# A change to a kernel

A Trainium2 kernel in Tile for eight cores. Each change is traced through the code before it is run; then its result is given, and at the end why.

## The inputs

From the reference program:

~~~python
D_MODEL = 2048
BATCH = 1
SEQ = 256
DEPTH = 1
CHUNK = 64
HEAD_DIM = 128
N_MIX_HEADS = D_MODEL // HEAD_DIM
SB_HEADS = N_MIX_HEADS // 2
RET_HEADS = N_MIX_HEADS - SB_HEADS
SB_WIDTH = SB_HEADS * HEAD_DIM
RET_WIDTH = RET_HEADS * HEAD_DIM
MIX_WIDTH = SB_WIDTH + RET_WIDTH
IN_WIDTH = 3 * SB_WIDTH + 4 * RET_WIDTH
Q_BLOCK = 128
ROPE_THETA = 10000.0
PEER_HEADS = 8
PEER_KEYS = 128
PEER_EXPERTS = PEER_KEYS * PEER_KEYS
PEER_KEY_DIM = 256
PEER_HALF = PEER_KEY_DIM // 2
PEER_TOPK = 16
PEER_TOKEN_BLOCK = 128
LN_EPS = 1e-5
NORM_EPS = 1e-6
DEEPNORM_ALPHA = (2.0 * DEPTH) ** 0.25
DEEPNORM_BETA = (8.0 * DEPTH) ** -0.25
kernel_name = 'hybrid_sb_retention_peer_block'
_drawn_inputs = setup_float32
def setup_float32(seed: int = 0) -> dict:
    key = jax.random.key(0)
    ks = jax.random.split(key, 14)
    f32 = jnp.float32
    def nrm(k, shape, scale):
        return scale * jax.random.normal(k, shape, f32)
    return {
        'x': jax.random.normal(ks[0], (BATCH, SEQ, D_MODEL), f32),
        'w_in': nrm(ks[1], (DEPTH, D_MODEL, IN_WIDTH), D_MODEL ** -0.5),
        'sb_norm_w': 1.0 + nrm(ks[2], (DEPTH, SB_WIDTH), 0.02),
        'ret_norm_w': 1.0 + nrm(ks[3], (DEPTH, RET_WIDTH), 0.02),
        'w_out': nrm(ks[4], (DEPTH, MIX_WIDTH, D_MODEL), DEEPNORM_BETA * MIX_WIDTH ** -0.5),
        'ln1_w': 1.0 + nrm(ks[5], (DEPTH, D_MODEL), 0.02),
        'ln1_b': nrm(ks[6], (DEPTH, D_MODEL), 0.02),
        'w_pq': nrm(ks[7], (DEPTH, D_MODEL, PEER_HEADS * PEER_KEY_DIM), D_MODEL ** -0.5),
        'sub_keys': nrm(ks[8], (DEPTH, PEER_HEADS, 2, PEER_KEYS, PEER_HALF), PEER_HALF ** -0.5),
        'expert_u': nrm(ks[9], (DEPTH, PEER_EXPERTS, D_MODEL), D_MODEL ** -0.5),
        'expert_v': nrm(ks[10], (DEPTH, PEER_EXPERTS, D_MODEL), DEEPNORM_BETA),
        'ln2_w': 1.0 + nrm(ks[11], (DEPTH, D_MODEL), 0.02),
        'ln2_b': nrm(ks[12], (DEPTH, D_MODEL), 0.02),
    }
def setup_float32(seed=0):
    import zlib
    import numpy as np
    out = dict(_drawn_inputs(seed))
    spreads = {}
    factors = {'ret_norm_w': 3.145, 'ln2_w': 8.46, 'ln2_b': 8.457, 'sb_norm_w': 2.842}
    for name, (base, spread) in spreads.items():
        noise = np.random.default_rng([zlib.crc32(name.encode()), seed]).standard_normal(out[name].shape)
        drawn = base * np.exp(spread * noise) if base else spread * noise
        out[name] = __import__('jax').numpy.asarray(drawn.astype(out[name].dtype))
    for name, factor in factors.items():
        out[name] = (out[name] * factor).astype(out[name].dtype)
    return out
def setup_inputs():
    return {k: jnp.asarray(v).astype(jnp.bfloat16) for k, v in setup_float32(0).items()}
~~~

## The kernel

This version passes the check below.

~~~python
import math
from contextlib import ExitStack
import ml_dtypes
import numpy as np
import concourse.bass as bass
import concourse.tile as tile
from concourse import masks, mybir
BF = mybir.dt.bfloat16
F32 = mybir.dt.float32
U32 = mybir.dt.uint32
HF = mybir.dt.float16
ACT = mybir.ActivationFunctionType
OP = mybir.AluOpType
ALL = ("core_a", "core_b", "hbm")
GROUPS = [list(range(8))]
ALPHA = 2.0 ** 0.25
SCALE = 128.0 ** -0.5
LN_EPS = 1e-5
NORM_EPS = 1e-6
def input_shard_spec():
    return {
        "w_out": (None, None, ALL),
        "w_pq": (None, None, ALL),
        "sb_norm_w": (None, ALL),
        "ret_norm_w": (None, ALL),
        "ln1_w": (None, ALL),
        "ln1_b": (None, ALL),
        "sub_keys": (None, ALL, None, None, None),
        "expert_u": (None, ALL, None),
        "expert_v": (None, ALL, None),
    }
def _tables():
    inv = 10000.0 ** (-np.arange(0, 128, 2, dtype=np.float64) / 128)
    ang = np.arange(256)[None, :] * np.concatenate([inv, inv])[:, None]
    cs = np.concatenate([np.cos(ang), np.sin(ang)], 1)
    i = np.arange(256)
    dec = np.zeros((8, 128, 384))
    for h in range(8):
        lg = math.log1p(-(2.0 ** (-5.0 - h)))
        d = np.exp(lg * np.abs(i[:, None] - i[None, :])) * ((i[:, None] // 64) <= (i[None, :] // 64))
        dec[h, :, 0:256] = d[0:128]
        dec[h, :, 256:384] = d[128:256, 128:256]
    qs = np.ones((8, 128, 1))
    qs[1] = SCALE
    qs[5] = SCALE
    p = np.arange(128)
    tok = p // 8
    blk = (tok[:, None] == tok[None, :]) / 2048.0
    row = p % 8
    sel = (np.arange(8)[:, None] == row[None, :]).astype(np.float64)
    bf = ml_dtypes.bfloat16
    return cs.astype(bf), dec.reshape(1024, 384).astype(bf), qs.reshape(1024, 1).astype(np.float32), blk.astype(np.float32), sel.astype(bf)
def kernel(tc, ins, outs):
    nc = tc.nc
    pid = nc.partition_id()
    cs_d, dec_d, qs_d, blk_d, sel_d = (nc.inline_tensor(a, name=n) for a, n in zip(_tables(), ("cstab", "dectab", "qstab", "blktab", "seltab")))
    with ExitStack() as es:
        _build(tc, nc, pid, ins, outs, es, cs_d, dec_d, qs_d, blk_d, sel_d)
def _build(tc, nc, pid, ins, outs, es, cs_d, dec_d, qs_d, blk_d, sel_d):
    x = ins["x"][0]
    w_in = ins["w_in"][0].rearrange("(k p) c -> p k c", p=128)
    w_out = ins["w_out"][0].rearrange("(k p) c -> p k c", p=128)
    w_pq = ins["w_pq"][0].rearrange("(k p) c -> p k c", p=128)
    eu = ins["expert_u"][0].rearrange("(n p) d -> p n d", p=128)
    ev = ins["expert_v"][0].rearrange("(n p) d -> p n d", p=128)
    out = outs[0][0]
    V, S, G, P = nc.vector, nc.scalar, nc.gpsimd, nc.tensor
    C = es.enter_context(tc.sbuf_pool(name="consts", bufs=1))
    M = es.enter_context(tc.sbuf_pool(name="arena", bufs=1))
    PT = es.enter_context(tc.psum_pool(name="pt", bufs=2))
    PA = es.enter_context(tc.psum_pool(name="pa", bufs=6))
    def mm(o, l, r, start=False, stop=True):
        return P.matmul(o, lhsT=l, rhs=r, start=start, stop=stop, skip_group_check=True)
    def pa():
        return PA.tile([128, 512], F32, name="acc")
    def sync_after(ins_, other):
        tc.add_manual_dep(ins_.ins, other.ins.name, mybir.DependencyInfo(mybir.DependencyClass.Sync, mybir.DependencyReason.DATA), reason="gate")
    class Region:
        def __init__(self, lo, hi):
            self.cur, self.hi = lo * 1024, hi * 1024
        def tile(self, shape, dt, name):
            n = int(np.prod(shape[1:])) * (4 if dt in (F32, U32) else 2)
            n = (n + 31) // 32 * 32
            assert self.cur + n <= self.hi, (name, self.cur, n, self.hi)
            t_ = M.tile(shape, dt, name=name, offset=self.cur)
            self.cur += n
            return t_
    uT = C.tile([128, 16, 2048], BF, name="uT")
    x1T = C.tile([128, 8, 2, 256], HF, name="x1T")
    Gt = C.tile([128, 16, 256], BF, name="Gt")
    ident = C.tile([128, 128], BF, name="ident")
    identh = C.tile([128, 128], HF, name="identh")
    trineg = C.tile([128, 128], HF, name="trineg")
    negones = C.tile([128, 128], HF, name="negones")
    o128 = C.tile([128, 128], BF, name="o128")
    o2048 = C.tile([128, 1], BF, name="o2048")
    rot = C.tile([128, 128], BF, name="rot")
    negmask = C.tile([128, 128], BF, name="negmask")
    cen = C.tile([128, 128], BF, name="cen")
    iota2 = C.tile([128, 256], BF, name="iota2")
    cs = C.tile([128, 512], BF, name="cs")
    dec = C.tile([128, 384], BF, name="dec")
    qs = C.tile([128, 1], F32, name="qs")
    nw = C.tile([128, 8], BF, name="nw")
    skn = C.tile([128, 2, 128], BF, name="skn")
    skT = C.tile([128, 2, 128], BF, name="skT")
    w2r = C.tile([128, 2, 256], F32, name="w2r")
    xres = C.tile([128, 2, 256], BF, name="xres")
    epsn = C.tile([128, 1], F32, name="epsn")
    epsl = C.tile([128, 1], F32, name="epsl")
    ebase = C.tile([128, 1], F32, name="ebase")
    ones8 = C.tile([8, 128], F32, name="ones8")
    blk = C.tile([128, 128], F32, name="blk")
    sel = C.tile([8, 128], BF, name="sel")
    w2b = C.tile([8, 2, 256], BF, name="w2b")
    win = Region(0, 32).tile([128, 16, 1024], BF, "win")
    xs = Region(32, 40).tile([128, 2, 2048], BF, "xs")
    xT = Region(40, 48).tile([128, 16, 256], BF, "xT")
    wo = Region(48, 56).tile([128, 16, 256], BF, "wo")
    wp = Region(56, 64).tile([128, 16, 256], BF, "wp")
    uslot = [72, 104, 108] + [4 * i for i in range(8)] + [72] + [4 * i for i in range(4)]
    ust = [Region(o, o + 4) for o in uslot]
    masks.make_identity(nc, ident[:])
    V.tensor_copy(identh[:], ident[:])
    V.memset(epsn[:], NORM_EPS)
    V.memset(epsl[:], LN_EPS)
    V.memset(ebase[:], math.e)
    V.memset(ones8[:], 1.0)
    V.memset(o128[:], 1.0 / 128)
    V.memset(o2048[:], 1.0 / 2048)
    V.memset(negones[:], -1.0)
    V.tensor_scalar(cen[:], ident[:], -1.0 / 128, None, op0=OP.add)
    G.memset(trineg[:], -1.0)
    G.affine_select(out=trineg[:], in_=trineg[:], compare_op=OP.is_ge, fill=0.0, base=0, pattern=[[-1, 128]], channel_multiplier=1)
    G.memset(negmask[:], -30000.0)
    G.affine_select(out=negmask[:], in_=negmask[:], compare_op=OP.is_ge, fill=0.0, base=0, pattern=[[-1, 128]], channel_multiplier=1)
    G.memset(rot[:], 0.0)
    G.affine_select(out=rot[:], in_=rot[:], compare_op=OP.not_equal, fill=-1.0, base=-64, pattern=[[-1, 128]], channel_multiplier=1)
    G.affine_select(out=rot[:], in_=rot[:], compare_op=OP.not_equal, fill=1.0, base=64, pattern=[[-1, 128]], channel_multiplier=1)
    G.iota(iota2[:].rearrange("p (i b) -> p i b", b=2), pattern=[[1, 128], [0, 2]], base=0, channel_multiplier=0, allow_small_or_imprecise_dtypes=True)
    S.preload_act_table_set("natural_log_exp_and_others")
    ms = es.enter_context(tc.manual_schedule(engines={mybir.EngineType.PE, mybir.EngineType.Activation, mybir.EngineType.DVE, mybir.EngineType.SP}))
    mcol = ((pid + 6) % 7) * 1024
    xv = x.rearrange("(a p) d -> p a d", p=128)
    for what in ("x0", "w0", "x1", "w1", "w2", "x2", "w3", "w4", "x3", "w5", "w6", "w7"):
        q = int(what[1])
        if what[0] == "x":
            nc.sync.dma_start(out=xs[:, :, q * 512 : (q + 1) * 512], in_=xv[:, :, q * 512 : (q + 1) * 512])
        else:
            nc.sync.dma_start(out=win[:, 2 * q : 2 * q + 2, :], in_=w_in[:, 2 * q : 2 * q + 2, bass.ds(mcol, 1024)])
    nc.sync.dma_start(out=qs[:], in_=qs_d[bass.ds(pid * 128, 128), :])
    nc.sync.dma_start(out=cs[:], in_=cs_d[:, :])
    nc.sync.dma_start(out=dec[:], in_=dec_d[bass.ds(pid * 128, 128), :])
    nc.sync.dma_start(out=nw[:, 0:1], in_=ins["sb_norm_w"].rearrange("o p -> p o"))
    nc.sync.dma_start(out=nw[:, 1:2], in_=ins["ret_norm_w"].rearrange("o p -> p o"))
    nc.sync.dma_start(out=nw[:, 2:4], in_=ins["ln1_w"].rearrange("o (j p) -> p (o j)", p=128))
    nc.sync.dma_start(out=nw[:, 4:6], in_=ins["ln1_b"].rearrange("o (j p) -> p (o j)", p=128))
    us = [None] * 16
    bulk = []
    def load(o, i, after=None, depth=99):
        d = nc.sync.dma_start(out=o, in_=i)
        if after is not None:
            sync_after(d, after)
        if len(bulk) >= depth:
            sync_after(d, bulk[-depth])
        bulk.append(d)
    def load_u(i, **kw):
        us[i] = ust[i].tile([128, 2048], BF, f"us{i}")
        load(us[i][:], eu[:, i, :], **kw)
    for i in range(3):
        load_u(i)
    def evac(i, o, a):
        if i % 2 == 0:
            return V.tensor_copy(o, a)
        return S.copy(o, a)
    def warm(n):
        pt = PT.tile([128, 8, 128], BF, name="tr")
        for j in range(n):
            P.transpose(pt[:, j % 8, :], ident[:], ident[:])
    def x_chunk(c):
        pt = PT.tile([128, 4, 2, 128], BF, name="tr")
        for kk in range(4):
            for tt in range(2):
                k = c * 4 + kk
                P.transpose(pt[:, kk, tt, :], xs[:, tt, k * 128 : (k + 1) * 128], ident[:])
        evac(c, xT[:, c * 4 : c * 4 + 4, :], pt[:].rearrange("p k a t -> p k (a t)"))
    pp = [pa() for _ in range(4)]
    def proj(c):
        for k in range(4 * c, 4 * c + 4):
            for i in range(8):
                mm(pp[i // 2][:, (i % 2) * 256 : (i % 2 + 1) * 256], win[:, k, i * 128 : (i + 1) * 128], xT[:, k, :], start=(k == 0 and i % 2 == 0), stop=(k == 15))
    warm(28)
    x_chunk(0)
    x_chunk(1)
    proj(0)
    x_chunk(2)
    proj(1)
    x_chunk(3)
    proj(2)
    proj(3)
    Ap = Region(76, 104)
    Rp = Region(104, 115)
    Qp = Region(64, 72)
    snd = Ap.tile([128, 8, 256], BF, "snd")
    rcv = Ap.tile([128, 8, 256], BF, "rcv")
    for i in range(4):
        o = snd[:, 2 * i : 2 * i + 2, :]
        a = pp[i][:].rearrange("p (a t) -> p a t", a=2)
        if i % 2 == 0:
            V.tensor_scalar(o, a, qs[:, 0:1], None, op0=OP.mult)
        else:
            pe_ = S.activation(o, a, ACT.Copy, scale=qs[:, 0:1])
    def exch(dst, src, **kw):
        with tc.collective(replica_groups=GROUPS, shared_outs=[dst], sems=1) as cc:
            (r,) = cc.sems
            cc.remote_dma_broadcast_einops(dst, src, remote_sem=r, **kw)
            cc.wait_inc(r, 16, acquire=[dst])
    units = iter([(i, hb) for i in range(16) for hb in range(2)])
    def fill(n, eng=None):
        for _ in range(n):
            u = next(units, None)
            if u is None:
                return
            i, hb = u
            pt = PT.tile([128, 8, 128], BF, name="tr")
            for j in range(8):
                k = hb * 8 + j
                P.transpose(pt[:, j, :], us[i][:, k * 128 : (k + 1) * 128], ident[:])
            evac(hb if eng is None else eng, uT[:, hb * 8 : (hb + 1) * 8, i * 128 : (i + 1) * 128], pt[:])
    exch(rcv[:], snd[:], rearrange="R p S f -> S p R f")
    load_u(3, after=pe_)
    load(wo[:], w_out)
    load_u(4)
    load_u(5)
    fill(4)
    qT, kT, vT, rqT, rkT, rvT, rgT = (rcv[:, m + 1, :] for m in range(7))
    mxA = Region(64, 72)
    mixs = Ap.tile([128, 2, 256], HF, "mixs")
    z = pa()
    mm(z[:, 0:256], kT[:, 0:128], qT, start=True)
    mm(z[:, 256:384], kT[:, 128:256], qT[:, 128:256])
    mm(z[:, 0:128], ident[:], negmask[:])
    mm(z[:, 256:384], ident[:], negmask[:])
    pr = pa()
    rqk = rcv[:, 4:6, :]
    mm(pr[:], rot[:], rqk, start=True)
    pv = pa()
    for kt in range(2):
        mm(pv[:, kt * 128 : (kt + 1) * 128], vT[:, kt * 128 : (kt + 1) * 128], ident[:], start=(kt == 0))
    for kt in range(2):
        mm(pv[:, 256 + kt * 128 : 256 + (kt + 1) * 128], rvT[:, kt * 128 : (kt + 1) * 128], cen[:])
    ab = Ap.tile([128, 384], F32, "ab")
    gs = Ap.tile([128, 256], F32, "gs")
    S.activation(ab[:], z[:, 0:384], ACT.Abs)
    S.activation(ab[:], ab[:], ACT.Exp, scale=-1.0)
    S.activation(ab[:], ab[:], ACT.Ln, bias=1.0)
    S.activation(gs[:], rgT, ACT.Exp, scale=-1.0)
    S.activation(gs[:], gs[:], ACT.Ln, bias=1.0)
    S.activation(gs[:], gs[:], ACT.Exp, scale=-1.0)
    r1 = Ap.tile([128, 2, 256], F32, "r1")
    r2 = Ap.tile([128, 2, 256], F32, "r2")
    rr = Ap.tile([128, 2, 256], BF, "rr")
    V.tensor_tensor(r1[:], rqk, cs[:, 0:256].unsqueeze(1).to_broadcast([128, 2, 256]), op=OP.mult)
    V.tensor_tensor(r2[:], pr[:].rearrange("p (a t) -> p a t", a=2), cs[:, 256:512].unsqueeze(1).to_broadcast([128, 2, 256]), op=OP.mult)
    V.tensor_tensor(rr[:], r1[:], r2[:], op=OP.add)
    sp = Ap.tile([128, 384], HF, "sp")
    V.scalar_tensor_tensor(sp[:], z[:, 0:384], 0.0, ab[:], op0=OP.max, op1=OP.add)
    vv = Ap.tile([128, 512], BF, "vv")
    V.tensor_copy(vv[:], pv[:])
    ps = pa()
    mm(ps[:, 0:256], rr[:, 1, 0:128], rr[:, 0, :], start=True)
    mm(ps[:, 256:384], rr[:, 1, 128:256], rr[:, 0, 128:256])
    mm(z[:, 0:256], trineg[:], sp[:, 0:256])
    mm(z[:, 128:256], negones[:], sp[:, 256:384])
    mm(z[:, 256:384], trineg[:], sp[:, 256:384])
    aT = Ap.tile([128, 384], BF, "aT")
    S.activation(aT[:], z[:, 0:384], ACT.Exp)
    sT = Ap.tile([128, 384], BF, "sT")
    V.tensor_tensor(sT[:], ps[:, 0:384], dec[:], op=OP.mult)
    pso, pro = pa(), pa()
    mm(pro[:, 0:256], vv[:, 256:384], sT[:, 0:256], start=True)
    mm(pro[:, 128:256], vv[:, 384:512], sT[:, 256:384])
    mm(pso[:, 0:256], vv[:, 0:128], aT[:, 0:256], start=True)
    mm(pso[:, 128:256], vv[:, 128:256], aT[:, 256:384])
    sq = Ap.tile([128, 512], BF, "sq")
    S.activation(sq[:, 256:512], pro[:, 0:256], ACT.Square)
    S.activation(sq[:, 0:256], pso[:, 0:256], ACT.Square)
    V.tensor_tensor(gs[:], rgT, gs[:], op=OP.mult)
    V.scalar_tensor_tensor(gs[:], gs[:], nw[:, 1:2], pro[:, 0:256], op0=OP.mult, op1=OP.mult)
    pn = [pa(), pa()]
    rs = Ap.tile([128, 512], F32, "rs")
    mxr = mxA.tile([128, 8, 256], HF, "mxr")
    mxs = mxA.tile([128, 8, 256], HF, "mxs")
    with tc.collective(replica_groups=GROUPS, shared_outs=[mxr[:], mxs[:]], sems=2) as cc:
        for h, dst in ((1, mxr), (0, mxs)):
            c = slice(h * 256, (h + 1) * 256)
            mm(pn[h][:, 0:256], o128[:], sq[:, c], start=True)
            S.activation(rs[:, c], pn[h][:, 0:256], ACT.Ln, bias=epsn[:])
            g0 = S.activation(rs[:, c], rs[:, c], ACT.Exp, scale=-0.5)
            if h:
                V.tensor_tensor(mixs[:, 1, :], gs[:], rs[:, c], op=OP.mult)
            else:
                V.scalar_tensor_tensor(mixs[:, 0, :], pso[:, 0:256], nw[:, 0:1], rs[:, c], op0=OP.mult, op1=OP.mult)
            cc.remote_dma_broadcast_einops(dst[:], mixs[:, h, :], remote_sem=cc.sems[1 - h], repeat="R p f -> S p R f")
        cc.wait_inc(cc.sems[0], 16, acquire=[mxr[:]])
        cc.wait_inc(cc.sems[1], 16, acquire=[mxs[:]])
    load_u(6, after=g0)
    load_u(7)
    load(wp[:], w_pq)
    fill(4)
    Lp = Region(76, 96)
    y = Lp.tile([128, 2, 256], F32, "y")
    yb = Lp.tile([128, 2, 256], BF, "yb")
    ysq = Lp.tile([128, 2, 256], BF, "ysq")
    py = [pa(), pa()]
    for j in range(2):
        for k in range(8):
            mm(py[j][:, 0:256], wo[:, k + 8, j * 128 : (j + 1) * 128], mxr[:, k, :], start=(k == 0), stop=False)
    fill(2)
    for j in range(2):
        for k in range(8):
            mm(py[j][:, 0:256], wo[:, k, j * 128 : (j + 1) * 128], mxs[:, k, :], stop=(k == 7))
        V.scalar_tensor_tensor(y[:, j, :], xT[:, bass.ds(pid * 2 + j, 1), :].rearrange("p a t -> p (a t)"), ALPHA, py[j][:, 0:256], op0=OP.mult, op1=OP.add)
        S.activation(ysq[:, j, :], y[:, j, :], ACT.Square)
        V.tensor_copy(yb[:, j, :], y[:, j, :])
    pst = pa()
    for j in range(2):
        mm(pst[0:1, 0:256], o2048[:], yb[:, j, :], start=(j == 0), stop=(j == 1))
        mm(pst[0:1, 256:512], o2048[:], ysq[:, j, :], start=False, stop=(j == 1))
    st = Lp.tile([1, 512], F32, "st")
    g1 = V.tensor_copy(st[:, 0:256], pst[0:1, 0:256])
    S.copy(st[:, 256:512], pst[0:1, 256:512])
    sts = Lp.tile([8, 512], F32, "sts")
    exch(sts[:], st[:], repeat="R p f -> S (R p) f")
    for i in range(8, 11):
        load_u(i, after=g1 if i == 8 else None)
    nc.sync.dma_start(out=skn[:], in_=ins["sub_keys"][0, 0].rearrange("c k d -> k c d"))
    for a, nm in enumerate(("ln2_w", "ln2_b")):
        nc.sync.dma_start(out=w2b[:, a, :], in_=ins[nm][0].rearrange("(q f) -> q f", q=8))
    nc.sync.dma_start(out=blk[:], in_=blk_d[:, :])
    nc.sync.dma_start(out=sel[:], in_=sel_d[:, :])
    fill(2, 1)
    pst2 = pa()
    mm(pst2[:, 0:256], ones8[:], sts[:, 0:256], start=True)
    mm(pst2[:, 256:512], ones8[:], sts[:, 256:512])
    fill(2, 1)
    m2 = Lp.tile([128, 256], F32, "m2")
    S.activation(m2[:], pst2[:, 0:256], ACT.Square)
    V.tensor_tensor(y[:], y[:], pst2[:, 0:256].unsqueeze(1).to_broadcast([128, 2, 256]), op=OP.subtract)
    V.tensor_tensor(m2[:], pst2[:, 256:512], m2[:], op=OP.subtract)
    S.activation(m2[:], m2[:], ACT.Ln, bias=epsl[:])
    S.activation(m2[:], m2[:], ACT.Exp, scale=-0.5)
    nwf = Lp.tile([128, 2], F32, "nwf")
    S.copy(nwf[:], nw[:, 4:6])
    x1m = Lp.tile([128, 2, 256], HF, "x1m")
    x1a = Lp.tile([128, 2, 256], BF, "x1a")
    for j in range(2):
        g2 = V.scalar_tensor_tensor(y[:, j, :], y[:, j, :], nw[:, 2 + j : 3 + j], m2[:], op0=OP.mult, op1=OP.mult)
        if j == 0:
            S.activation(x1m[:, j, :], y[:, j, :], ACT.Identity, bias=nwf[:, j : j + 1])
        else:
            V.tensor_scalar(x1m[:, j, :], y[:, j, :], nw[:, 4 + j : 5 + j], None, op0=OP.add)
    exch(x1T[:].rearrange("p r a t -> p r (a t)"), x1m[:].rearrange("p a t -> p (a t)"), repeat="R p f -> S p R f")
    for i in range(11, 16):
        load_u(i, after=g2 if i == 11 else None)
    for j in range(2):
        V.tensor_scalar(x1a[:, j, :], y[:, j, :], nw[:, 4 + j : 5 + j], ALPHA, op0=OP.add, op1=OP.mult)
    prs = PT.tile([128, 2, 2, 128], BF, name="tr")
    for tt in range(2):
        for j in range(2):
            P.transpose(prs[:, tt, j, :], x1a[:, j, tt * 128 : (tt + 1) * 128], ident[:])
    x1n = Lp.tile([128, 2, 256], BF, "x1n")
    S.copy(x1n[:], prs[:].rearrange("p a b c -> p a (b c)"))
    for tt in range(2):
        exch(xres[:, tt, :], x1n[:, tt, :], rearrange="R (S t) f -> S (t R) f")
    pk = PT.tile([128, 2, 128], BF, name="tr")
    for c in range(2):
        P.transpose(pk[:, c, :], skn[:, c, :], ident[:])
    V.tensor_copy(skT[:], pk[:])
    pw2 = pa()
    mm(pw2[:], sel[:], w2b[:].rearrange("p a f -> p (a f)"), start=True)
    S.copy(w2r[:].rearrange("p a f -> p (a f)"), pw2[:])
    fill(4)
    pq = [pa(), pa()]
    qh = Qp.tile([128, 2, 256], BF, "qh")
    ql = Qp.tile([128, 2, 256], BF, "ql")
    psc = [pa(), pa()]
    def q_mm(j, ks):
        for k in ks:
            mm(pq[j][:, 0:256], wp[:, k, j * 128 : (j + 1) * 128], x1T[:, k // 2, k % 2, :], start=(k == 0), stop=(k == 15))
    def q_split(j):
        S.copy(qh[:, j, :], pq[j][:, 0:256])
        V.tensor_tensor(ql[:, j, :], pq[j][:, 0:256], qh[:, j, :], op=OP.subtract)
    def scores(c):
        for tt in range(2):
            for i, s_ in enumerate((qh, ql)):
                mm(psc[c][:, tt * 128 : (tt + 1) * 128], s_[:, c, tt * 128 : (tt + 1) * 128], skT[:, c, :], start=(tt == 0 and i == 0), stop=(i == 1))
    q_mm(0, range(16))
    q_split(0)
    q_mm(1, range(8))
    scores(0)
    q_mm(1, range(8, 16))
    q_split(1)
    def u_tile(i):
        ph = pa()
        for k in range(16):
            mm(ph[:, 0:256], uT[:, k, i * 128 : (i + 1) * 128], x1T[:, k // 2, k % 2, :], start=(k == 0), stop=(k == 15))
        gel.append(S.activation(Gt[:, i, :], ph[:, 0:256], ACT.Gelu))
        if i >= 3:
            load(vt[i - 3][:], ev[:, i - 3, :], after=gel[i - 2])
    gel, vt = [], []
    for i in range(16):
        vt.append(M.tile([128, 2048], BF, name=f"v{i}", offset=4096 * i))
    s1 = Qp.tile([128, 2, 2, 128], F32, "s1")
    S.preload_act_table_set("gelu_and_others")
    v16 = Rp.tile([128, 2, 2, 16], F32, "v16")
    i16 = Rp.tile([128, 2, 2, 16], U32, "i16")
    cand = Rp.tile([128, 2, 16, 16], F32, "cand")
    cand2 = Rp.tile([128, 2, 256], F32, "cand2")
    best = Rp.tile([128, 2, 16], F32, "best")
    pos = Rp.tile([128, 2, 16], U32, "pos")
    abu = Rp.tile([128, 2, 2, 16], U32, "abu")
    abf = Rp.tile([128, 2, 2, 16], BF, "abf")
    i16f = Rp.tile([128, 2, 2, 16], BF, "i16f")
    eq = Rp.tile([128, 2, 2, 16, 16], BF, "eq")
    gex = Rp.tile([128, 2, 16], F32, "gex")
    gsum = Rp.tile([128, 2, 2], F32, "gsum")
    pick = Rp.tile([128, 2, 3, 16], BF, "pick")
    fill(2, 1)
    scores(1)
    iota16 = iota2[:, 0:32].rearrange("p (a b) -> p a b", b=2)[:, :, 0]
    for c in range(2):
        sc = [psc[c][:, tt * 128 : (tt + 1) * 128] for tt in range(2)]
        for tt in range(2):
            V.max(v16[:, tt, c, 0:8], sc[tt])
        for tt in range(2):
            V.match_replace(s1[:, tt, c, :], v16[:, tt, c, 0:8], sc[tt], imm_value=-3e38)
            V.max_index(i16[:, tt, c, 0:8], v16[:, tt, c, 0:8], sc[tt])
        for tt in range(2):
            V.max(v16[:, tt, c, 8:16], s1[:, tt, c, :])
        for tt in range(2):
            V.max_index(i16[:, tt, c, 8:16], v16[:, tt, c, 8:16], s1[:, tt, c, :])
    cf = [cand[:, tt].rearrange("p a b -> p (a b)") for tt in range(2)]
    for tt in range(2):
        V.tensor_tensor(cand[:, tt], v16[:, tt, 0, :].unsqueeze(2).to_broadcast([128, 16, 16]), v16[:, tt, 1, :].unsqueeze(1).to_broadcast([128, 16, 16]), op=OP.add)
    V.tensor_copy(i16f[:], i16[:])
    for tt in range(2):
        V.max(best[:, tt, 0:8], cf[tt])
    for tt in range(2):
        V.match_replace(cand2[:, tt, :], best[:, tt, 0:8], cf[tt], imm_value=-3e38)
    for tt in range(2):
        V.max(best[:, tt, 8:16], cand2[:, tt, :])
    for tt in range(2):
        V.tensor_scalar(gex[:, tt, :], best[:, tt, :], best[:, tt, 0:1], None, op0=OP.subtract)
        G.tensor_tensor(gex[:, tt, :], ebase[:].to_broadcast([128, 16]), gex[:, tt, :], op=OP.pow)
    for tt in range(2):
        V.max_index(pos[:, tt, 0:8], best[:, tt, 0:8], cf[tt])
        V.max_index(pos[:, tt, 8:16], best[:, tt, 8:16], cand2[:, tt, :])
    V.tensor_scalar(abu[:, :, 0, :], pos[:], 4, None, op0=OP.logical_shift_right)
    V.tensor_scalar(abu[:, :, 1, :], pos[:], 15, None, op0=OP.bitwise_and)
    V.tensor_copy(abf[:], abu[:])
    for tt in range(2):
        V.tensor_tensor(eq[:, tt], abf[:, tt].unsqueeze(3).to_broadcast([128, 2, 16, 16]), iota16.unsqueeze(1).unsqueeze(1).to_broadcast([128, 2, 16, 16]), op=OP.is_equal)
    for tt in range(2):
        V.tensor_tensor(eq[:, tt], eq[:, tt], i16f[:, tt].unsqueeze(2).to_broadcast([128, 2, 16, 16]), op=OP.mult)
    with nc.allow_low_precision("indices below 128 are exact"):
        for tt in range(2):
            V.tensor_reduce(pick[:, tt, 0:2, :], eq[:, tt], axis=mybir.AxisListType.X, op=OP.add)
    V.tensor_reduce(gsum[:, :, 0:1], gex[:], axis=mybir.AxisListType.X, op=OP.add)
    V.reciprocal(gsum[:, :, 1:2], gsum[:, :, 0:1])
    V.tensor_tensor(pick[:, :, 2, :], gex[:], gsum[:, :, 1:2].to_broadcast([128, 2, 16]), op=OP.mult)
    for i in range(6):
        fill(2, 1)
        u_tile(i)
    ptk = PT.tile([16, 2, 3, 128], BF, name="tr")
    for tt in range(2):
        for v in range(3):
            P.transpose(ptk[:, tt, v, :], pick[:, tt, v, :], ident[:])
    psnd = Rp.tile([16, 8, 3, 32], BF, "psnd")
    prcv = Rp.tile([128, 3, 32], BF, "prcv")
    for tt in range(2):
        V.tensor_copy(psnd[:, tt * 4 : (tt + 1) * 4], ptk[:, tt].rearrange("p v (s t) -> p s v t", s=4))
    exch(prcv[:].rearrange("p v t -> p (v t)"), psnd[:].rearrange("p s v t -> p (s v t)"), rearrange="R p (S f) -> S (R p) f")
    u_tile(6)
    fill(2, 1)
    u_tile(7)
    Wp = Region(64, 96)
    O1 = Wp.tile([128, 16, 256], BF, "O1")
    O2 = Wp.tile([128, 16, 256], BF, "O2")
    Ws = Wp.tile([128, 128, 32], BF, "Ws")
    Wr = Wp.tile([128, 8, 16, 32], BF, "Wr")
    def r4(t_):
        return t_.rearrange("p a (i b) -> p a i b", b=2)
    def pk4(v):
        return prcv[:, v, :].rearrange("p (a b) -> p a b", b=2).unsqueeze(2).to_broadcast([128, 16, 128, 2])
    io4 = iota2[:].rearrange("p (i b) -> p i b", b=2).unsqueeze(1).to_broadcast([128, 16, 128, 2])
    W4 = [128, 4, 128, 2]
    io4 = iota2[:].rearrange("p (i b) -> p i b", b=2).unsqueeze(1).to_broadcast(W4)
    def w_group(g):
        a4 = slice(g * 4, g * 4 + 4)
        o1, o2 = r4(O1[:, a4, :]), r4(O2[:, a4, :])
        V.tensor_tensor(o1, io4, pk4(0)[:, a4], op=OP.is_equal)
        V.tensor_tensor(o2, io4, pk4(1)[:, a4], op=OP.is_equal)
        V.tensor_tensor(o2, o2, pk4(2)[:, a4], op=OP.mult)
        for hb in range(2):
            pw = pa()
            for s_ in range(4):
                t_ = hb * 4 + s_
                mm(pw[:, s_ * 128 : (s_ + 1) * 128], o2[:, t_ // 2, :, t_ % 2], o1[:, t_ // 2, :, t_ % 2], start=(s_ == 0))
            t0 = g * 8 + hb * 4
            S.copy(Ws[:, :, t0 : t0 + 4].rearrange("p i t -> p t i"), pw[:].rearrange("p (t i) -> p t i", t=4))
    for g in range(4):
        u_tile(8 + g)
        w_group(g)
    exch(Wr[:].rearrange("p r i t -> p r (i t)"), Ws[:].rearrange("p i t -> p (i t)"), rearrange="R p (S f) -> S p R f")
    for i in range(12, 16):
        u_tile(i)
    for i in range(13, 16):
        load(vt[i][:], ev[:, i, :], after=gel[i])
    S.preload_act_table_set("natural_log_exp_and_others")
    for i in range(16):
        g_ = Gt[:, i, :].rearrange("p (r t) -> p r t", r=8)
        V.tensor_tensor(g_, g_, Wr[:, :, i, :], op=OP.mult)
    T = [Region(64 + 20 * tt, 84 + 20 * tt) for tt in range(2)]
    ob = [[T[tt].tile([128, 1024], BF, f"ob{tt}{h}") for h in range(2)] for tt in range(2)]
    orc = [[T[tt].tile([128, 8, 128], BF, f"orc{tt}{h}") for h in range(2)] for tt in range(2)]
    fg = [T[tt].tile([128, 8, 256], BF, f"fg{tt}") for tt in range(2)]
    def v_half(tt, h, mid=()):
        ps_ = [pa() for _ in range(2)]
        for i in range(16):
            vh = vt[i][:].rearrange("p (q h f) -> p h q f", q=8, h=2)[:, h]
            for c in range(2):
                mm(ps_[c][:], Gt[:, i, tt * 128 : (tt + 1) * 128], vh[:, 4 * c : 4 * c + 4, :], start=(i == 0), stop=(i == 15))
            for at, f in mid:
                if at == i:
                    f()
        for c in range(2):
            evac(c, ob[tt][h][:, c * 512 : (c + 1) * 512], ps_[c][:])
        exch(orc[tt][h][:], ob[tt][h][:], rearrange="R (S t) (q f) -> S (t q) R f", sizes={"q": 8})
    ps2, ag, fo, fb = ({}, {}, {}, {})
    def gather_sum(tt, h):
        if h == 0:
            ps2[tt] = pa()
            mm(ps2[tt][:, 0:256], ident[:], xres[:, tt, :], start=True, stop=False)
        for r in range(8):
            mm(ps2[tt][:, h * 128 : (h + 1) * 128], ident[:], orc[tt][h][:, r, :], stop=(r == 7))
    def stats(tt):
        ag[tt] = T[tt].tile([128, 4], F32, f"ag{tt}")
        fo[tt] = T[tt].tile([128, 256], F32, f"fo{tt}")
        V.tensor_reduce(ag[tt][:, 0:1], ps2[tt][:, 0:256], axis=mybir.AxisListType.X, op=OP.add)
        S.activation(fo[tt][:], ps2[tt][:, 0:256], ACT.Square, accum_out=ag[tt][:, 1:2])
    def apply(tt):
        pm = pa()
        mm(pm[:, 0:2], blk[:], ag[tt][:, 0:2], start=True)
        V.tensor_copy(ag[tt][:, 2:4], pm[:, 0:2])
        V.scalar_tensor_tensor(ag[tt][:, 1:2], ag[tt][:, 2:3], ag[tt][:, 2:3], ag[tt][:, 3:4], op0=OP.mult, op1=OP.subtract)
        S.activation(ag[tt][:, 1:2], ag[tt][:, 1:2], ACT.Ln, scale=-1.0, bias=epsl[:])
        S.activation(ag[tt][:, 1:2], ag[tt][:, 1:2], ACT.Exp, scale=-0.5)
        fb[tt] = T[tt].tile([128, 256], BF, f"fb{tt}")
        V.scalar_tensor_tensor(fo[tt][:], ps2[tt][:, 0:256], ag[tt][:, 2:3], w2r[:, 0, :], op0=OP.subtract, op1=OP.mult)
        V.scalar_tensor_tensor(fb[tt][:], fo[tt][:], ag[tt][:, 1:2], w2r[:, 1, :], op0=OP.mult, op1=OP.add)
        exch(fg[tt][:], fb[tt][:], repeat="R p f -> S p R f")
        nc.sync.dma_start(out=out[tt * 128 : (tt + 1) * 128, :].rearrange("(r t) (q f) -> (t q) r f", r=8, q=8), in_=fg[tt][:])
    def sum1(tt):
        gather_sum(tt, 1)
        stats(tt)
    v_half(0, 0)
    v_half(0, 1, [(6, lambda: gather_sum(0, 0))])
    v_half(1, 0, [(6, lambda: sum1(0)), (10, lambda: apply(0))])
    v_half(1, 1, [(6, lambda: gather_sum(1, 0))])
    sum1(1)
    apply(1)
~~~

## The check

Each version is built for the chip and then run in the instruction-level simulator with its race detector on. The run must end, and the outputs must be finite and agree with the reference within bounds. A version can fail by a data race, a semaphore race, a deadlock, NaN or inf, wrong values, a read of memory that it has not written, or a refusal by the build. The simulator fills memory that was never written with NaN and refuses most reads of bytes that still belong to an earlier tile. Tile gives a tile its slot at its first write; tiles of one tag take their slots in the order in which the code first writes them, while other ready work may be reordered; a deadlock over slots is found when the kernel is built.

## Change 1, to the kernel above

~~~diff
--- before.py
+++ after.py
@@ -112,6 +112,8 @@
     ones8 = C.tile([8, 128], F32, name="ones8")
     blk = C.tile([128, 128], F32, name="blk")
     sel = C.tile([8, 128], BF, name="sel")
+    sts = C.tile([8, 512], F32, name="sts")
+    prcv = C.tile([128, 3, 32], BF, name="prcv")
     w2b = C.tile([8, 2, 256], BF, name="w2b")
     win = Region(0, 32).tile([128, 16, 1024], BF, "win")
     xs = Region(32, 40).tile([128, 2, 2048], BF, "xs")
@@ -155,6 +157,11 @@
     nc.sync.dma_start(out=nw[:, 1:2], in_=ins["ret_norm_w"].rearrange("o p -> p o"))
     nc.sync.dma_start(out=nw[:, 2:4], in_=ins["ln1_w"].rearrange("o (j p) -> p (o j)", p=128))
     nc.sync.dma_start(out=nw[:, 4:6], in_=ins["ln1_b"].rearrange("o (j p) -> p (o j)", p=128))
+    nc.sync.dma_start(out=skn[:], in_=ins["sub_keys"][0, 0].rearrange("c k d -> k c d"))
+    for a, nm in enumerate(("ln2_w", "ln2_b")):
+        nc.sync.dma_start(out=w2b[:, a, :], in_=ins[nm][0].rearrange("(q f) -> q f", q=8))
+    nc.sync.dma_start(out=blk[:], in_=blk_d[:, :])
+    nc.sync.dma_start(out=sel[:], in_=sel_d[:, :])
     us = [None] * 16
     bulk = []
     def load(o, i, after=None, depth=99):
@@ -174,9 +181,9 @@
             return V.tensor_copy(o, a)
         return S.copy(o, a)
     def warm(n):
-        pt = PT.tile([128, 8, 128], BF, name="tr")
+        pt = pa()
         for j in range(n):
-            P.transpose(pt[:, j % 8, :], ident[:], ident[:])
+            mm(pt[:, 0:128], ident[:], ident[:], start=True)
     def x_chunk(c):
         pt = PT.tile([128, 4, 2, 128], BF, name="tr")
         for kk in range(4):
@@ -210,31 +217,60 @@
             V.tensor_scalar(o, a, qs[:, 0:1], None, op0=OP.mult)
         else:
             pe_ = S.activation(o, a, ACT.Copy, scale=qs[:, 0:1])
-    def exch(dst, src, **kw):
-        with tc.collective(replica_groups=GROUPS, shared_outs=[dst], sems=1) as cc:
-            (r,) = cc.sems
-            cc.remote_dma_broadcast_einops(dst, src, remote_sem=r, **kw)
-            cc.wait_inc(r, 16, acquire=[dst])
+    class Block:
+        def __init__(self, outs_):
+            self.cm = tc.collective(replica_groups=GROUPS, shared_outs=outs_, sems=len(outs_))
+            self.cc = self.cm.__enter__()
+            self.i = 0
+        def send(self, dst, src, **kw):
+            sem = self.cc.sems[self.i]
+            self.i += 1
+            self.cc.remote_dma_broadcast_einops(dst, src, remote_sem=sem, **kw)
+            return lambda: self.cc.wait_inc(sem, 16, acquire=[dst])
+        def exch(self, dst, src, **kw):
+            self.send(dst, src, **kw)()
+        def close(self):
+            self.cm.__exit__(None, None, None)
+    mxA = Region(64, 72)
+    mxr = mxA.tile([128, 8, 256], HF, "mxr")
+    mxs = mxA.tile([128, 8, 256], HF, "mxs")
+    B1 = Block([rcv[:], mxr[:], mxs[:], sts[:], x1T[:].rearrange("p r a t -> p r (a t)"), xres[:, 0, :], xres[:, 1, :], prcv[:].rearrange("p v t -> p (v t)")])
+    exch = B1.exch
     units = iter([(i, hb) for i in range(16) for hb in range(2)])
-    def fill(n, eng=None):
+    def fill_pe(n):
+        done = []
         for _ in range(n):
             u = next(units, None)
             if u is None:
-                return
+                break
             i, hb = u
             pt = PT.tile([128, 8, 128], BF, name="tr")
             for j in range(8):
                 k = hb * 8 + j
                 P.transpose(pt[:, j, :], us[i][:, k * 128 : (k + 1) * 128], ident[:])
+            done.append((i, hb, pt))
+        return done
+    def fill_ev(done, eng=None):
+        for i, hb, pt in done:
             evac(hb if eng is None else eng, uT[:, hb * 8 : (hb + 1) * 8, i * 128 : (i + 1) * 128], pt[:])
+    def fill(n, eng=None):
+        for _ in range(n):
+            fill_ev(fill_pe(1), eng)
     exch(rcv[:], snd[:], rearrange="R p S f -> S p R f")
     load_u(3, after=pe_)
     load(wo[:], w_out)
     load_u(4)
-    load_u(5)
-    fill(4)
+    pk = PT.tile([128, 2, 128], BF, name="tr")
+    for c in range(2):
+        P.transpose(pk[:, c, :], skn[:, c, :], ident[:])
+    V.tensor_copy(skT[:], pk[:])
+    pw2 = pa()
+    mm(pw2[:], sel[:], w2b[:].rearrange("p a f -> p (a f)"), start=True)
+    S.copy(w2r[:].rearrange("p a f -> p (a f)"), pw2[:])
+    nwf = C.tile([128, 2], F32, name="nwf")
+    S.copy(nwf[:], nw[:, 4:6])
+    fill(3, 0)
     qT, kT, vT, rqT, rkT, rvT, rgT = (rcv[:, m + 1, :] for m in range(7))
-    mxA = Region(64, 72)
     mixs = Ap.tile([128, 2, 256], HF, "mixs")
     z = pa()
     mm(z[:, 0:256], kT[:, 0:128], qT, start=True)
@@ -289,25 +325,24 @@
     V.scalar_tensor_tensor(gs[:], gs[:], nw[:, 1:2], pro[:, 0:256], op0=OP.mult, op1=OP.mult)
     pn = [pa(), pa()]
     rs = Ap.tile([128, 512], F32, "rs")
-    mxr = mxA.tile([128, 8, 256], HF, "mxr")
-    mxs = mxA.tile([128, 8, 256], HF, "mxs")
-    with tc.collective(replica_groups=GROUPS, shared_outs=[mxr[:], mxs[:]], sems=2) as cc:
-        for h, dst in ((1, mxr), (0, mxs)):
-            c = slice(h * 256, (h + 1) * 256)
-            mm(pn[h][:, 0:256], o128[:], sq[:, c], start=True)
-            S.activation(rs[:, c], pn[h][:, 0:256], ACT.Ln, bias=epsn[:])
-            g0 = S.activation(rs[:, c], rs[:, c], ACT.Exp, scale=-0.5)
-            if h:
-                V.tensor_tensor(mixs[:, 1, :], gs[:], rs[:, c], op=OP.mult)
-            else:
-                V.scalar_tensor_tensor(mixs[:, 0, :], pso[:, 0:256], nw[:, 0:1], rs[:, c], op0=OP.mult, op1=OP.mult)
-            cc.remote_dma_broadcast_einops(dst[:], mixs[:, h, :], remote_sem=cc.sems[1 - h], repeat="R p f -> S p R f")
-        cc.wait_inc(cc.sems[0], 16, acquire=[mxr[:]])
-        cc.wait_inc(cc.sems[1], 16, acquire=[mxs[:]])
-    load_u(6, after=g0)
-    load_u(7)
-    load(wp[:], w_pq)
-    fill(4)
+    waits = []
+    for h, dst in ((1, mxr), (0, mxs)):
+        c = slice(h * 256, (h + 1) * 256)
+        mm(pn[h][:, 0:256], o128[:], sq[:, c], start=True)
+        S.activation(rs[:, c], pn[h][:, 0:256], ACT.Ln, bias=epsn[:])
+        S.activation(rs[:, c], rs[:, c], ACT.Exp, scale=-0.5)
+        if h:
+            V.tensor_tensor(mixs[:, 1, :], gs[:], rs[:, c], op=OP.mult)
+        else:
+            g0 = V.scalar_tensor_tensor(mixs[:, 0, :], pso[:, 0:256], nw[:, 0:1], rs[:, c], op0=OP.mult, op1=OP.mult)
+        waits.append(B1.send(dst[:], mixs[:, h, :], repeat="R p f -> S p R f"))
+    for w_ in waits:
+        w_()
+    for i in range(5, 8):
+        load_u(i, after=g0 if i == 5 else None)
+    for _ in range(4):
+        fill(1)
+        warm(6)
     Lp = Region(76, 96)
     y = Lp.tile([128, 2, 256], F32, "y")
     yb = Lp.tile([128, 2, 256], BF, "yb")
@@ -316,7 +351,6 @@
     for j in range(2):
         for k in range(8):
             mm(py[j][:, 0:256], wo[:, k + 8, j * 128 : (j + 1) * 128], mxr[:, k, :], start=(k == 0), stop=False)
-    fill(2)
     for j in range(2):
         for k in range(8):
             mm(py[j][:, 0:256], wo[:, k, j * 128 : (j + 1) * 128], mxs[:, k, :], stop=(k == 7))
@@ -330,28 +364,21 @@
     st = Lp.tile([1, 512], F32, "st")
     g1 = V.tensor_copy(st[:, 0:256], pst[0:1, 0:256])
     S.copy(st[:, 256:512], pst[0:1, 256:512])
-    sts = Lp.tile([8, 512], F32, "sts")
     exch(sts[:], st[:], repeat="R p f -> S (R p) f")
     for i in range(8, 11):
         load_u(i, after=g1 if i == 8 else None)
-    nc.sync.dma_start(out=skn[:], in_=ins["sub_keys"][0, 0].rearrange("c k d -> k c d"))
-    for a, nm in enumerate(("ln2_w", "ln2_b")):
-        nc.sync.dma_start(out=w2b[:, a, :], in_=ins[nm][0].rearrange("(q f) -> q f", q=8))
-    nc.sync.dma_start(out=blk[:], in_=blk_d[:, :])
-    nc.sync.dma_start(out=sel[:], in_=sel_d[:, :])
-    fill(2, 1)
+    fill(2, 0)
+    warm(6)
     pst2 = pa()
     mm(pst2[:, 0:256], ones8[:], sts[:, 0:256], start=True)
     mm(pst2[:, 256:512], ones8[:], sts[:, 256:512])
-    fill(2, 1)
+    held = fill_pe(2)
     m2 = Lp.tile([128, 256], F32, "m2")
     S.activation(m2[:], pst2[:, 0:256], ACT.Square)
     V.tensor_tensor(y[:], y[:], pst2[:, 0:256].unsqueeze(1).to_broadcast([128, 2, 256]), op=OP.subtract)
     V.tensor_tensor(m2[:], pst2[:, 256:512], m2[:], op=OP.subtract)
     S.activation(m2[:], m2[:], ACT.Ln, bias=epsl[:])
     S.activation(m2[:], m2[:], ACT.Exp, scale=-0.5)
-    nwf = Lp.tile([128, 2], F32, "nwf")
-    S.copy(nwf[:], nw[:, 4:6])
     x1m = Lp.tile([128, 2, 256], HF, "x1m")
     x1a = Lp.tile([128, 2, 256], BF, "x1a")
     for j in range(2):
@@ -361,8 +388,9 @@
         else:
             V.tensor_scalar(x1m[:, j, :], y[:, j, :], nw[:, 4 + j : 5 + j], None, op0=OP.add)
     exch(x1T[:].rearrange("p r a t -> p r (a t)"), x1m[:].rearrange("p a t -> p (a t)"), repeat="R p f -> S p R f")
+    load(wp[:], w_pq, after=g2)
     for i in range(11, 16):
-        load_u(i, after=g2 if i == 11 else None)
+        load_u(i)
     for j in range(2):
         V.tensor_scalar(x1a[:, j, :], y[:, j, :], nw[:, 4 + j : 5 + j], ALPHA, op0=OP.add, op1=OP.mult)
     prs = PT.tile([128, 2, 2, 128], BF, name="tr")
@@ -371,16 +399,23 @@
             P.transpose(prs[:, tt, j, :], x1a[:, j, tt * 128 : (tt + 1) * 128], ident[:])
     x1n = Lp.tile([128, 2, 256], BF, "x1n")
     S.copy(x1n[:], prs[:].rearrange("p a b c -> p a (b c)"))
-    for tt in range(2):
-        exch(xres[:, tt, :], x1n[:, tt, :], rearrange="R (S t) f -> S (t R) f")
-    pk = PT.tile([128, 2, 128], BF, name="tr")
-    for c in range(2):
-        P.transpose(pk[:, c, :], skn[:, c, :], ident[:])
-    V.tensor_copy(skT[:], pk[:])
-    pw2 = pa()
-    mm(pw2[:], sel[:], w2b[:].rearrange("p a f -> p (a f)"), start=True)
-    S.copy(w2r[:].rearrange("p a f -> p (a f)"), pw2[:])
+    for w_ in [B1.send(xres[:, tt, :], x1n[:, tt, :], rearrange="R (S t) f -> S (t R) f") for tt in range(2)]:
+        w_()
+    S.preload_act_table_set("gelu_and_others")
+    fill_ev(held)
     fill(4)
+    def u_tile(i):
+        ph = pa()
+        for k in range(16):
+            mm(ph[:, 0:256], uT[:, k, i * 128 : (i + 1) * 128], x1T[:, k // 2, k % 2, :], start=(k == 0), stop=(k == 15))
+        gel.append(S.activation(Gt[:, i, :], ph[:, 0:256], ACT.Gelu))
+        if i >= 3:
+            load(vt[i - 3][:], ev[:, i - 3, :], after=gel[i - 2])
+    gel, vt = [], []
+    for i in range(16):
+        vt.append(M.tile([128, 2048], BF, name=f"v{i}", offset=4096 * i))
+    for i in range(3):
+        u_tile(i)
     pq = [pa(), pa()]
     qh = Qp.tile([128, 2, 256], BF, "qh")
     ql = Qp.tile([128, 2, 256], BF, "ql")
@@ -400,19 +435,7 @@
     q_mm(1, range(8))
     scores(0)
     q_mm(1, range(8, 16))
-    q_split(1)
-    def u_tile(i):
-        ph = pa()
-        for k in range(16):
-            mm(ph[:, 0:256], uT[:, k, i * 128 : (i + 1) * 128], x1T[:, k // 2, k % 2, :], start=(k == 0), stop=(k == 15))
-        gel.append(S.activation(Gt[:, i, :], ph[:, 0:256], ACT.Gelu))
-        if i >= 3:
-            load(vt[i - 3][:], ev[:, i - 3, :], after=gel[i - 2])
-    gel, vt = [], []
-    for i in range(16):
-        vt.append(M.tile([128, 2048], BF, name=f"v{i}", offset=4096 * i))
     s1 = Qp.tile([128, 2, 2, 128], F32, "s1")
-    S.preload_act_table_set("gelu_and_others")
     v16 = Rp.tile([128, 2, 2, 16], F32, "v16")
     i16 = Rp.tile([128, 2, 2, 16], U32, "i16")
     cand = Rp.tile([128, 2, 16, 16], F32, "cand")
@@ -426,8 +449,6 @@
     gex = Rp.tile([128, 2, 16], F32, "gex")
     gsum = Rp.tile([128, 2, 2], F32, "gsum")
     pick = Rp.tile([128, 2, 3, 16], BF, "pick")
-    fill(2, 1)
-    scores(1)
     iota16 = iota2[:, 0:32].rearrange("p (a b) -> p a b", b=2)[:, :, 0]
     for c in range(2):
         sc = [psc[c][:, tt * 128 : (tt + 1) * 128] for tt in range(2)]
@@ -436,6 +457,10 @@
         for tt in range(2):
             V.match_replace(s1[:, tt, c, :], v16[:, tt, c, 0:8], sc[tt], imm_value=-3e38)
             V.max_index(i16[:, tt, c, 0:8], v16[:, tt, c, 0:8], sc[tt])
+        if c == 0:
+            q_split(1)
+            fill(2, 1)
+            scores(1)
         for tt in range(2):
             V.max(v16[:, tt, c, 8:16], s1[:, tt, c, :])
         for tt in range(2):
@@ -469,7 +494,7 @@
     V.tensor_reduce(gsum[:, :, 0:1], gex[:], axis=mybir.AxisListType.X, op=OP.add)
     V.reciprocal(gsum[:, :, 1:2], gsum[:, :, 0:1])
     V.tensor_tensor(pick[:, :, 2, :], gex[:], gsum[:, :, 1:2].to_broadcast([128, 2, 16]), op=OP.mult)
-    for i in range(6):
+    for i in range(3, 7):
         fill(2, 1)
         u_tile(i)
     ptk = PT.tile([16, 2, 3, 128], BF, name="tr")
@@ -477,11 +502,10 @@
         for v in range(3):
             P.transpose(ptk[:, tt, v, :], pick[:, tt, v, :], ident[:])
     psnd = Rp.tile([16, 8, 3, 32], BF, "psnd")
-    prcv = Rp.tile([128, 3, 32], BF, "prcv")
     for tt in range(2):
         V.tensor_copy(psnd[:, tt * 4 : (tt + 1) * 4], ptk[:, tt].rearrange("p v (s t) -> p s v t", s=4))
     exch(prcv[:].rearrange("p v t -> p (v t)"), psnd[:].rearrange("p s v t -> p (s v t)"), rearrange="R p (S f) -> S (R p) f")
-    u_tile(6)
+    B1.close()
     fill(2, 1)
     u_tile(7)
     Wp = Region(64, 96)
@@ -494,6 +518,7 @@
     def pk4(v):
         return prcv[:, v, :].rearrange("p (a b) -> p a b", b=2).unsqueeze(2).to_broadcast([128, 16, 128, 2])
     io4 = iota2[:].rearrange("p (i b) -> p i b", b=2).unsqueeze(1).to_broadcast([128, 16, 128, 2])
+    B2 = Block([Wr[:].rearrange("p r i t -> p r (i t)")])
     W4 = [128, 4, 128, 2]
     io4 = iota2[:].rearrange("p (i b) -> p i b", b=2).unsqueeze(1).to_broadcast(W4)
     def w_group(g):
@@ -512,7 +537,8 @@
     for g in range(4):
         u_tile(8 + g)
         w_group(g)
-    exch(Wr[:].rearrange("p r i t -> p r (i t)"), Ws[:].rearrange("p i t -> p (i t)"), rearrange="R p (S f) -> S p R f")
+    B2.exch(Wr[:].rearrange("p r i t -> p r (i t)"), Ws[:].rearrange("p i t -> p (i t)"), rearrange="R p (S f) -> S p R f")
+    B2.close()
     for i in range(12, 16):
         u_tile(i)
     for i in range(13, 16):
@@ -525,6 +551,7 @@
     ob = [[T[tt].tile([128, 1024], BF, f"ob{tt}{h}") for h in range(2)] for tt in range(2)]
     orc = [[T[tt].tile([128, 8, 128], BF, f"orc{tt}{h}") for h in range(2)] for tt in range(2)]
     fg = [T[tt].tile([128, 8, 256], BF, f"fg{tt}") for tt in range(2)]
+    B3 = Block([orc[0][0][:], orc[0][1][:], fg[0][:], orc[1][0][:], orc[1][1][:], fg[1][:]])
     def v_half(tt, h, mid=()):
         ps_ = [pa() for _ in range(2)]
         for i in range(16):
@@ -536,8 +563,8 @@
                     f()
         for c in range(2):
             evac(c, ob[tt][h][:, c * 512 : (c + 1) * 512], ps_[c][:])
-        exch(orc[tt][h][:], ob[tt][h][:], rearrange="R (S t) (q f) -> S (t q) R f", sizes={"q": 8})
-    ps2, ag, fo, fb = ({}, {}, {}, {})
+        B3.exch(orc[tt][h][:], ob[tt][h][:], rearrange="R (S t) (q f) -> S (t q) R f", sizes={"q": 8})
+    ps2, ag, fo, fb, sm = ({}, {}, {}, {}, {})
     def gather_sum(tt, h):
         if h == 0:
             ps2[tt] = pa()
@@ -547,11 +574,13 @@
     def stats(tt):
         ag[tt] = T[tt].tile([128, 4], F32, f"ag{tt}")
         fo[tt] = T[tt].tile([128, 256], F32, f"fo{tt}")
-        V.tensor_reduce(ag[tt][:, 0:1], ps2[tt][:, 0:256], axis=mybir.AxisListType.X, op=OP.add)
-        S.activation(fo[tt][:], ps2[tt][:, 0:256], ACT.Square, accum_out=ag[tt][:, 1:2])
+        sm[tt] = T[tt].tile([128, 8], F32, f"sm{tt}"), T[tt].tile([128, 8], F32, f"sq{tt}")
+        V.tensor_reduce(sm[tt][0][:, 0:1], ps2[tt][:, 0:256], axis=mybir.AxisListType.X, op=OP.add)
+        S.activation(fo[tt][:], ps2[tt][:, 0:256], ACT.Square, accum_out=sm[tt][1][:, 0:1])
     def apply(tt):
         pm = pa()
-        mm(pm[:, 0:2], blk[:], ag[tt][:, 0:2], start=True)
+        mm(pm[:, 0:1], blk[:], sm[tt][0][:, 0:1], start=True)
+        mm(pm[:, 1:2], blk[:], sm[tt][1][:, 0:1])
         V.tensor_copy(ag[tt][:, 2:4], pm[:, 0:2])
         V.scalar_tensor_tensor(ag[tt][:, 1:2], ag[tt][:, 2:3], ag[tt][:, 2:3], ag[tt][:, 3:4], op0=OP.mult, op1=OP.subtract)
         S.activation(ag[tt][:, 1:2], ag[tt][:, 1:2], ACT.Ln, scale=-1.0, bias=epsl[:])
@@ -559,7 +588,7 @@
         fb[tt] = T[tt].tile([128, 256], BF, f"fb{tt}")
         V.scalar_tensor_tensor(fo[tt][:], ps2[tt][:, 0:256], ag[tt][:, 2:3], w2r[:, 0, :], op0=OP.subtract, op1=OP.mult)
         V.scalar_tensor_tensor(fb[tt][:], fo[tt][:], ag[tt][:, 1:2], w2r[:, 1, :], op0=OP.mult, op1=OP.add)
-        exch(fg[tt][:], fb[tt][:], repeat="R p f -> S p R f")
+        B3.exch(fg[tt][:], fb[tt][:], repeat="R p f -> S p R f")
         nc.sync.dma_start(out=out[tt * 128 : (tt + 1) * 128, :].rearrange("(r t) (q f) -> (t q) r f", r=8, q=8), in_=fg[tt][:])
     def sum1(tt):
         gather_sum(tt, 1)
@@ -567,6 +596,7 @@
     v_half(0, 0)
     v_half(0, 1, [(6, lambda: gather_sum(0, 0))])
     v_half(1, 0, [(6, lambda: sum1(0)), (10, lambda: apply(0))])
-    v_half(1, 1, [(6, lambda: gather_sum(1, 0))])
+    v_half(1, 1, [(8, lambda: gather_sum(1, 0))])
     sum1(1)
     apply(1)
+    B3.close()
~~~

### Trace

1. Hunks in order.
- `sts`, `prcv` become tiles of `C`.
- The DMAs of `skn`, `w2b`, `blk`, `sel` move up on the SP queue.
- `warm` uses a `pa()` bank and matmuls in place of a "tr" tile and transposes.
- `exch` becomes `Block`. B1 covers eight destinations with one semaphore each; B2 covers one, B3 six.
- `fill` splits into `fill_pe` and `fill_ev`. `skT`, `w2r`, `nwf` are produced early.
- First fill 4→3. `mxr`/`mxs` are allocated earlier. `us5` and `wp` load later.
- Second fill becomes four `fill(1)` with `warm(6)`. `fill(2)` between the `py` loops is gone. One `fill(2, 1)` becomes `fill(2, 0)`, another `held = fill_pe(2)`.
- `u_tile(0..2)` move before `q_mm`. `q_split(1)`, `fill(2, 1)`, `scores(1)` move into `c == 0`. The loop `range(6)` becomes `range(3, 7)`. The separate `u_tile(6)` goes.
- `stats` writes `sm` tiles. `gather_sum(1, 0)` moves from 6 to 8.

2. Space. `C` before: 81920 (`uT`, `x1T`, `Gt`) + 10752 (mid-size tables) + 192 (six small tiles padded to 32) = 92864. Added: 2048 + 192 + 32 = 2272, giving 95136. The arena top is `Rp`, starting at 106496; without `prcv` its tiles sum to 9312, so it ends at 115808. The total is 210944. The Trainium skill puts usable space at about 208 KiB per partition, 212992 bytes. It fits, by about 1,900 bytes.

3. Do the early consumers have their data? `P.transpose(pk[:, c, :], skn[:, c, :], ident[:])` reads `skn`, whose DMA now sits after the `nw` loads. `mm(pw2[:], sel[:], w2b...)` reads `sel` and `w2b`, loaded beside it. `S.copy(nwf[:], nw[:, 4:6])` follows the `ln1_b` load. Every read has its writer earlier in code.

4. Semaphores. `send` takes `self.cc.sems[self.i]` and increments `i`. B1 uses: rcv 0, mxr 1, mxs 2, sts 3, x1T 4, xres 5 and 6, prcv 7. That is eight uses for eight entries, in the order of the list. B3's uses number four `orc` and two `fg`, so six. Within one block each semaphore is waited once, for 16, and two sends never share one. `waits.append(...)` captures `sem` per call, since `sem` is a local of `send`.

5. Are B1's destinations free when it opens? `mxr`/`mxs` lie at 64–72, which nothing used before. `sts`, `prcv`, `x1T`, `xres` are constants not written earlier. `rcv` is at 80–84 as before. Later `st` (80–82) and `qh` (64–65) reuse those bytes before `B1.close()`. Whether the closing code touches `shared_outs` is not printed, so nothing rests on it.

6. `held = fill_pe(2)` takes both slots of `PT` (bufs=2). Then `prs` is transposed before `fill_ev(held)`. Could that be a cycle? The held units are numbers 9 and 10 (counted in step 7): (4, hb 1) evacuates on ACT, (5, hb 0) on DVE. The ACT copy sits behind `S.copy(x1n[:], prs...)`, so that slot cannot free first. The DVE copy follows only the `x1a` operations and does not depend on `prs`, so its slot can free. With slots taken from a free pool, `prs` gets that one. A strictly rotating choice would hang; the free-pool rule argues against it.

7. Are all 32 units of `units` (16 tiles × 2 halves) still issued? Old count: 4 + 4 + 2 + 2 + 2 + 4 + 2 + 6×2 = 32, and the last `fill(2, 1)` found none. New count:
- `fill(3, 0)`: 3
- four `fill(1)`: 7
- the `fill(2)` between the `py` loops is removed: 7
- `fill(2, 0)`: 9
- `held = fill_pe(2)`: 11
- `fill(4)`: 15
- `fill(2, 1)` at `c == 0`, once: 17
- `for i in range(3, 7)`, two each: 19, 21, 23, 25
- `fill(2, 1)` after `B1.close()`: 27

No fill stands after that; the loop `for g in range(4)` holds only `u_tile(8 + g)` and `w_group(g)`.

8. Which bytes are missing? Unit n is (n // 2, n % 2). The last issued is 26 = (13, 0), which writes `uT[:, 0:8, 1664:1792]`. Units 27 to 31 never run: (13, 1), (14, 0), (14, 1), (15, 0), (15, 1). So `uT[:, 8:16, 1664:1792]` and `uT[:, :, 1792:2048]` have no writer. `uT` is a `C` tile with its own bytes, and the only write to it anywhere is the `evac` in `fill_ev`.

9. Who reads them? `for i in range(12, 16): u_tile(i)`. Trip 12 reads columns 1536–1663, written by units 24 and 25. Trip 13 reads `uT[:, k, 1664:1792]` for k = 0..15; from k = 8 the stationary operand is unwritten memory. Trips 14 and 15 read unwritten bytes from k = 0. Those bytes are NaN, and they would pass through Gelu into `Gt[:, 13:16, :]` and every output. This is independent of the schedule.

10. The early u tiles: `u_tile(0..2)` run with 15 units done, so tiles 0–6 are written. `u_tile(3)` has 19 and `u_tile(6)` 25. `u_tile(8 + g)` up to 11 needs unit 23, which is done.

11. Loads over live u tiles. v0 (offset 0) is first written in `u_tile(3)`, with 19 units issued, while `us12` at the same offset is read by units 24 and 25. v0 then waits on SP until unit 25, just before `u_tile(7)`. `us12` was loaded earlier on that queue, and no PE step up to there needs a v tile, so this delays without closing a cycle. v1 waits on unit 26, `us13`'s last issued read. `us14` loads over `us5` and waits on unit 11, in `fill(4)`; that too is reached.

12. Tail: `sm` tiles hold column 0 only, written by DVE and by ACT, and each matmul reads column 0. The second one lands in column 1 without `start`, where the first cleared the bank's bits, so it overwrites as intended.

13. Weighing. Steps 6 and 5 leave a slot or closing hazard that is only possible. Step 8 is certain on every schedule: five of 32 transposes are dropped, and `u_tile(13)` reads bytes nobody wrote. The forecast is a failure on that read of unwritten `uT`, with NaN as its symptom.

Verdict before the run: it reads memory that it has not written, or goes out of bounds (chance of passing: 3 in 100).

### Result

The version read memory that it had not written, or went out of bounds.

~~~text
concourse.bass_interp.WorkerFailure: Worker process crashed during simulation: 1 (exit code 1), 2 (exit code 1), 3 (exit code 1), 4 (exit code 1), 5 (exit code 1), 6 (exit code 1), 7 (exit code 1), 8 (exit code 1)
Worker 1 raised RuntimeError: Attempt to read data for sbuf tensor uT_113 (id: 6) accessed memory that's uninitialized
(The other workers' errors are in this exception's `raised`, and on stderr.)
~~~

## Trying a fix

Steps 7 to 9 found this fault. The message's `uT_113`, id 6, fits the `C` tile `uT`, whose columns from 1664 have missing halves because units 27 to 31 are never issued; all eight workers crash. The repair needs those five units before `u_tile(13)`.

~~~diff
--- before.py
+++ after.py
@@ -507,5 +507,5 @@
     exch(prcv[:].rearrange("p v t -> p (v t)"), psnd[:].rearrange("p s v t -> p (s v t)"), rearrange="R p (S f) -> S (R p) f")
     B1.close()
-    fill(2, 1)
+    fill(7, 1)
     u_tile(7)
     Wp = Region(64, 96)
~~~

Units issued become 25 + 7 = 32, so every column of `uT` is written before `u_tile(12)` and later. No tile is added, so space stays the same. The loads of v1, v2 and v3 now wait for units 27, 29 and 31; `us13` to `us15` are queued before them and PE needs no v tile until `v_half`, so no cycle is seen. The main risk is a fault in the later exchanges or tail that the stop hid. Chance of passing: 77 in 100.

The patched version passed the check.

The run confirms that with all 32 units issued the unwritten read is gone and nothing behind it fails the check; the patched version was not run on a chip. The patch cures the fault: `uT` gets its data. Seven units now stand together before `u_tile(7)`, ahead of the `w_group` calls. The try's "needs those five units before `u_tile(13)`" is stricter than the code: unit 27 is first needed by `u_tile(13)`, units 28 and 29 by `u_tile(14)`, and units 30 and 31 by `u_tile(15)`. By that count the loop `for g in range(4)` could have taken the five units too.

## Why change 1 failed

An iterator hands out only what is drawn from it: `units` holds one entry per half tile, and `fill_pe` ends quietly when it is empty but does nothing about entries left over. Nothing in the code checks that it was emptied. The kernel before the change was protected by its count: 32 units were drawn before its last `fill(2, 1)`, which found none.

On a chip the matmuls would multiply whatever those SBUF bytes held, giving wrong outputs: harm, by the code.

The trace in hindsight. The forecast was right, by the right cause. Step 7's count decided it, with step 8's list of missing units; both recount the same. Step 13 has false words: "five of 32 transposes are dropped" should be five of 32 units, or 40 of 256 transposes, and "with NaN as its symptom" does not match the message, which refuses the uninitialized read itself. Step 9's "they would pass through Gelu into `Gt[:, 13:16, :]` and every output" did not come about in the run: the refused read ended it before any NaN could spread. The 210944 bytes of step 2 recount the same. Step 6 rested on the free-pool rule for PSUM slots, and step 5 left open what the unprinted closing code does; the patched version keeps both arrangements and passes, so neither stops the build or the simulator. For step 5, that settles nothing about the chip.

To carry over. When a change moves, drops or resizes calls that draw work from a shared iterator, add up the draws again against the iterator's length, and check that each consumer's unit comes before it. Here the total fell from 32 to 27.
